# A change to a kernel

A Trainium2 kernel in Tile. Each change is traced through the code before it is run; then its result is given, and at the end why.

## The inputs

From the reference program:

~~~python
D_MODEL = 1024
BATCH = 1
SEQ = 1024
DEPTH = 1
DEC_BATCH = 8
DEC_SEQ = 16
PAST_LEN = 1024
CHUNK = 64
HEAD_DIM = 64
N_HEADS = D_MODEL // HEAD_DIM
N_HEADS_SB = N_HEADS // 2
N_HEADS_CB = N_HEADS - N_HEADS_SB
W_SB = N_HEADS_SB * HEAD_DIM
W_CB = N_HEADS_CB * HEAD_DIM
MIX_WIDTH = W_SB + W_CB
BAND_CHUNKS = 8
BAND = BAND_CHUNKS * CHUNK
REL_MAX = 128
D_FF = -(-8 * D_MODEL // (3 * 256)) * 256
PLE_DIM = 256
QBLOCK = 128
EPS = 1e-6
kernel_name = "hymba_stickbreak_chunkband_stream_step"
_drawn_inputs = setup_inputs
def setup_inputs(seed: int = 0) -> dict:
    key = jax.random.key(seed)
    ks = jax.random.split(key, 24)
    n = jax.random.normal
    f = jnp.float32
    lb = min(BAND, PAST_LEN)
    return {
        "x_prompt": n(ks[0], (BATCH, SEQ, D_MODEL), f),
        "x_sample": n(ks[1], (DEC_BATCH, DEC_SEQ, D_MODEL), f),
        "p_prompt": n(ks[2], (DEPTH, BATCH, SEQ, PLE_DIM), f),
        "p_sample": n(ks[3], (DEPTH, DEC_BATCH, DEC_SEQ, PLE_DIM), f),
        "cache_sb_k": n(ks[4], (DEPTH, DEC_BATCH, PAST_LEN, N_HEADS_SB, HEAD_DIM), f),
        "cache_sb_v": n(ks[5], (DEPTH, DEC_BATCH, PAST_LEN, N_HEADS_SB, HEAD_DIM), f),
        "cache_cb_k": n(ks[6], (DEPTH, DEC_BATCH, lb, N_HEADS_CB, HEAD_DIM), f),
        "cache_cb_v": n(ks[7], (DEPTH, DEC_BATCH, lb, N_HEADS_CB, HEAD_DIM), f),
        "g_mix": 1.0 + 0.05 * n(ks[8], (DEPTH, D_MODEL), f),
        "w_in": n(ks[9], (DEPTH, D_MODEL, 3 * MIX_WIDTH), f) * D_MODEL ** -0.5,
        "rel_table": 0.5 * n(ks[10], (DEPTH, 2 * REL_MAX + 1, N_HEADS_CB), f),
        "g_out_sb": 1.0 + 0.05 * n(ks[11], (DEPTH, W_SB), f),
        "g_out_cb": 1.0 + 0.05 * n(ks[12], (DEPTH, W_CB), f),
        "w_out": n(ks[13], (DEPTH, MIX_WIDTH, D_MODEL), f) * MIX_WIDTH ** -0.5,
        "g_ffn": 1.0 + 0.05 * n(ks[14], (DEPTH, D_MODEL), f),
        "w_gate": n(ks[15], (DEPTH, D_MODEL, D_FF), f) * D_MODEL ** -0.5,
        "w_up": n(ks[16], (DEPTH, D_MODEL, D_FF), f) * D_MODEL ** -0.5,
        "w_down": n(ks[17], (DEPTH, D_FF, D_MODEL), f) * D_FF ** -0.5,
        "g_ple": 1.0 + 0.05 * n(ks[18], (DEPTH, D_MODEL), f),
        "w_ple_gate": n(ks[19], (DEPTH, D_MODEL, D_MODEL), f) * D_MODEL ** -0.5,
        "w_ple_proj": n(ks[20], (DEPTH, PLE_DIM, D_MODEL), f) * PLE_DIM ** -0.5,
        "g_final": 1.0 + 0.05 * n(ks[21], (D_MODEL,), f),
    }
def setup_inputs(seed=0):
    import zlib
    import numpy as np
    out = dict(_drawn_inputs(seed))
    spreads = {}
    factors = {'g_ple': 21.545}
    for name, (base, spread) in spreads.items():
        noise = np.random.default_rng([zlib.crc32(name.encode()), seed]).standard_normal(out[name].shape)
        drawn = base * np.exp(spread * noise) if base else spread * noise
        out[name] = __import__('jax').numpy.asarray(drawn.astype(out[name].dtype))
    for name, factor in factors.items():
        out[name] = (out[name] * factor).astype(out[name].dtype)
    return out
~~~

## The kernel

This version passes the check below.

~~~python
from contextlib import ExitStack
from itertools import zip_longest
import numpy as np
import concourse.bacc as _bacc
import concourse.bass as bass
import concourse.tile as tile
from concourse import mybir
from concourse._compat import with_exitstack
from concourse.bass_utils import run_bass_kernel_spmd as _run
from concourse.masks import make_identity
F32 = mybir.dt.float32
F32R = mybir.dt.float32r
BF16 = mybir.dt.bfloat16
AF = mybir.ActivationFunctionType
ALU = mybir.AluOpType
AX = mybir.AxisListType
PSUM = bass.MemoryType.PSUM
DRAM = bass.MemoryType.DRAM
P = 128
D = 1024
KT = 8
NP = 8
NT = 9
HD = 64
DFF = 2816
EPS = 1e-6
NEG = -1e30
def interleave(main, side, ratio):
    due = 0.0
    for _ in main:
        due += ratio
        while due >= 1.0:
            due -= 1.0
            if next(side, "end") == "end":
                due = float("-inf")
    for _ in side:
        pass
@with_exitstack
def tile_hymba_step(
    ctx: ExitStack,
    tc: tile.TileContext,
    x_prompt: bass.AP,
    x_sample: bass.AP,
    p_prompt: bass.AP,
    p_sample: bass.AP,
    cache_sb_k: bass.AP,
    cache_sb_v: bass.AP,
    cache_cb_k: bass.AP,
    cache_cb_v: bass.AP,
    g_mix: bass.AP,
    w_in: bass.AP,
    rel: bass.AP,
    rel_new: bass.AP,
    g_out_sb: bass.AP,
    g_out_cb: bass.AP,
    w_out: bass.AP,
    g_ffn: bass.AP,
    w_gate: bass.AP,
    w_up: bass.AP,
    w_down: bass.AP,
    g_ple: bass.AP,
    w_ple_gate: bass.AP,
    w_ple_proj: bass.AP,
    g_final: bass.AP,
    consts: bass.AP,
    y_prompt: bass.AP,
    y_sample: bass.AP,
    sb_k_p: bass.AP,
    sb_v_p: bass.AP,
    cb_k_p: bass.AP,
    cb_v_p: bass.AP,
    sb_k_s: bass.AP,
    sb_v_s: bass.AP,
    cb_k_s: bass.AP,
    cb_v_s: bass.AP,
):
    nc = tc.nc
    V, A, G, T = nc.vector, nc.scalar, nc.gpsimd, nc.tensor
    cst = ctx.enter_context(tc.tile_pool(name="cst", bufs=1))
    dram = ctx.enter_context(tc.tile_pool(name="dram", bufs=1, space=DRAM))
    ident = cst.tile([P, P], F32, name="ident")
    make_identity(nc, ident)
    identb = cst.tile([P, P], BF16, name="identb")
    V.tensor_copy(identb, ident)
    maskb = cst.tile([P, P], BF16, name="maskb")
    G.memset(maskb, 0.0)
    G.affine_select(out=maskb, in_=maskb, pattern=[[-1, P]], compare_op=ALU.is_ge, fill=NEG, base=-1,
                    channel_multiplier=1)
    nhalf = cst.tile([P, 16], F32, name="nhalf")
    V.memset(nhalf, -0.5)
    twice = cst.tile([P, HD], F32, name="twice")
    V.tensor_copy(twice[0:HD], ident[0:HD, 0:HD])
    V.tensor_copy(twice[HD:P], ident[HD:P, HD:P])
    g_out = cst.tile([P, KT], F32, name="g_out")
    zero = cst.tile([P, P], F32, name="zero")
    V.memset(zero, 0.0)
    x_tok = [x_prompt[0, t * P : (t + 1) * P, :] for t in range(NP)] + [x_sample.rearrange("b i d -> (b i) d")]
    p_tok = [p_prompt[0, 0, t * P : (t + 1) * P, :] for t in range(NP)] + [
        p_sample[0].rearrange("b i d -> (b i) d")
    ]
    y_tok = [y_prompt[0, t * P : (t + 1) * P, :] for t in range(NP)] + [y_sample.rearrange("b i d -> (b i) d")]
    def mm3(out, ah, al, bh, bl, start, stop):
        T.matmul(out, lhsT=ah, rhs=bh, start=start, stop=False)
        T.matmul(out, lhsT=ah, rhs=bl, start=False, stop=False)
        T.matmul(out, lhsT=al, rhs=bh, start=False, stop=stop)
    def sub(eng, out, a, hi):
        eng.tensor_tensor(out, a, hi.bitcast(F32), op=ALU.subtract)
    def rstd_of(pool, ss, n, scale, tag):
        r = pool.tile([P, n], F32, name="r_" + tag, tag="r_" + tag)
        V.tensor_scalar(r[:, :n], ss, scale, EPS, op0=ALU.mult, op1=ALU.add)
        G.tensor_tensor(r[:, :n], r[:, :n], nhalf[:, :n], op=ALU.pow)
        return r
    def load_row(pool, src, tag):
        t_ = pool.tile([P, D], F32, name="row_" + tag, tag=tag)
        nc.sync.dma_start(t_, src.broadcast_to([P, D]))
        return t_
    class Chunks:
        def __init__(self, pool, pre, width, raws, pairs):
            self.pool, self.pre, self.width, self.raws, self.pairs = pool, pre, width, raws, pairs
        def raw(self, src, k, n):
            r = self.pool.tile([P, self.width], F32, name=self.pre + "raw", tag=self.pre + "raw", bufs=self.raws)
            v = r[:, : k * n].rearrange("p (k n) -> p k n", k=k)
            nc.sync.dma_start(v, src)
            return v
        def pair(self, k, n):
            out = []
            for part in ("hi", "lo"):
                t_ = self.pool.tile([P, self.width], F32R, name=self.pre + part, tag=self.pre + part, bufs=self.pairs)
                out.append(t_[:, : k * n].rearrange("p (k n) -> p k n", k=k))
            return out
        def parts(self, v, k, n, cuts, eng=None):
            h, l = self.pair(k, n)
            s = k // cuts
            for i in range(cuts):
                o = slice(i * s, (i + 1) * s)
                A.copy(h[:, o], v[:, o])
                sub(eng or G, l[:, o], v[:, o], h[:, o])
            return h, l
        def load(self, src, k, n, cuts=2):
            return self.parts(self.raw(src, k, n), k, n, cuts)
    def cols(w, c, n=256):
        return w[:, c * n : (c + 1) * n].rearrange("(k p) c -> p k c", p=P)
    class Transposed:
        def __init__(self):
            self.t = [[[None, None] for g in range(3)] for n in "hl"]
        def add(self, pool, half, name):
            for n in range(2):
                for g in range(3):
                    self.t[n][g][half] = pool.tile([P, KT // 2, 384], F32R, name=f"{name}{'hl'[n]}{g}{half}")
        def rows(self, g, k):
            return [self.t[n][g][k // 4][:, k % 4] for n in range(2)]
        def tok(self, t, k):
            g, o = divmod(t, 3)
            return [v[:, o * P : (o + 1) * P] for v in self.rows(g, k)]
        def dst(self, t, half):
            g, o = divmod(t, 3)
            return [self.t[n][g][half][:, :, o * P : (o + 1) * P] for n in range(2)]
    def transposed(pst, h, hT, t):
        for half in range(2):
            dh, dl = hT.dst(t, half)
            pt = pst.tile([P, 512], F32, name="pt", tag="T")
            for j in range(4):
                c = (half * 4 + j) * P
                T.transpose(pt[:, j * P : (j + 1) * P], h[:, c : c + P], ident)
            pv = pt.rearrange("p (k n) -> p k n", k=4)
            A.copy(dh, pv)
            sub(V, dl, pv, dh)
    def normed(pool, x, g_row, t, bufs=2):
        h = pool.tile([P, D], F32, name="hrow", tag="hrow", bufs=bufs)
        ss = pool.tile([P, 1], F32, name="ss", tag="ss")
        A.activation(h, x, AF.Square, accum_out=ss)
        r = rstd_of(pool, ss, 1, 1.0 / D, "n")
        V.scalar_tensor_tensor(h, x, r[:, 0:1], g_row, op0=ALU.mult, op1=ALU.mult)
        return h
    qkT = [[[dram.tile([4, P, NT * P], F32, name=f"{nm}T{g}{n}") for n in "hl"] for nm in "qk"] for g in range(2)]
    vhl = [dram.tile([2, NT * P, 512], F32, name=f"v{g}") for g in range(2)]
    mixp = [dram.tile([NP * P, P], F32, name=f"mixp{i}") for i in range(8)]
    proj = dram.tile([NT * P, D], F32, name="proj")
    mixs = [dram.tile([8 * P, HD], F32, name=f"mixs{i}") for i in range(2)]
    kv_prompt = {(0, 1): sb_k_p, (0, 2): sb_v_p, (1, 1): cb_k_p, (1, 2): cb_v_p}
    kv_sample = {(0, 1): sb_k_s, (0, 2): sb_v_s, (1, 1): cb_k_s, (1, 2): cb_v_s}
    def qkv_group(grp, ch, hT, stg, pso, pst):
        def parts(n, src, scale=1.0):
            hl = [stg.tile([P, 384], F32R, name=f"st{x}", tag=f"st{x}")[:, :n] for x in "hl"]
            if scale == 1.0:
                A.copy(hl[0], src)
                sub(V, hl[1], src, hl[0])
            else:
                A.activation(hl[0], src, AF.Copy, scale=scale)
                V.scalar_tensor_tensor(hl[1], src, scale, hl[0].bitcast(F32), op0=ALU.mult, op1=ALU.subtract)
            return [x.bitcast(F32) for x in hl]
        def transposed_out(w, c, g, hl):
            for x in range(2):
                nc.sync.dma_start(qkT[grp][w][x][c, :, g * 384 : (g + 1) * 384], hl[x])
        order = [(w, c) for w in (0, 1, 2) for c in range(2)]
        for i, (w, c) in enumerate(order):
                if i == 0:
                    nxt = ch.load(cols(w_in[0], (grp * 3 + w) * 2 + c), KT, 256, 4)
                wh, wl = nxt
                if i + 1 < len(order):
                    w2, c2 = order[i + 1]
                    nxt = ch.load(cols(w_in[0], (grp * 3 + w2) * 2 + c2), KT, 256, 2)
                if w == 0:
                    for pr in range(2):
                        m = slice(pr * P, (pr + 1) * P)
                        for g in range(3):
                            ps = pso.tile([P, 384], F32, name="ps", tag="O")
                            for k in range(KT):
                                mm3(ps, wh[:, k, m], wl[:, k, m], *hT.rows(g, k), k == 0, k == KT - 1)
                            transposed_out(0, c * 2 + pr, g, parts(384, ps, HD**-0.5))
                            yield
                    continue
                for g in range(3):
                    st = stg.tile([P, 3, 256], F32, name="st", tag="st", bufs=2)
                    for o in range(3):
                        ps = pso.tile([P, 256], F32, name="ps", tag="O")
                        for k in range(KT):
                            mm3(ps, *hT.tok(g * 3 + o, k), wh[:, k], wl[:, k], k == 0, k == KT - 1)
                        (V.tensor_copy if o % 2 else A.copy)(st[:, o], ps)
                        if o < 2:
                            yield
                    if w == 1:
                        for pr in range(2):
                            pt = pst.tile([P, 384], F32, name="pt", tag="T")
                            for o in range(3):
                                T.transpose(pt[:, o * P : (o + 1) * P], st[:, o, pr * P : (pr + 1) * P], ident)
                            transposed_out(1, c * 2 + pr, g, parts(384, pt))
                    else:
                        sv = stg.tile([P, 12, 2, HD], F32R, name="sv", tag="sv", bufs=1)
                        flat = st.rearrange("p t (h d) -> p (t h) d", d=HD)
                        A.copy(sv[:, :, 0, :], flat)
                        sub(G, sv[:, :, 1, :], flat, sv[:, :, 0, :])
                        nc.sync.dma_start(
                            vhl[grp][c, g * 384 : (g + 1) * 384, :].rearrange("(t p) n -> p t n", p=P),
                            sv.bitcast(F32).rearrange("p (t h) x d -> p t (h x d)", t=3),
                        )
                    first = 4 if grp else 0
                    ts_ = [t for t in range(g * 3, g * 3 + 3) if first <= t < NP]
                    if ts_:
                        lo, hi = ts_[0], ts_[-1] + 1
                        nc.sync.dma_start(
                            kv_prompt[grp, w][0, 0, (lo - first) * P : (hi - first) * P, c * 4 : c * 4 + 4, :]
                            .rearrange("(t p) h d -> p t (h d)", p=P),
                            st[:, lo - g * 3 : hi - g * 3],
                        )
                    if g == 2:
                        nc.sync.dma_start(
                            kv_sample[grp, w][0, :, :, c * 4 : c * 4 + 4, :].rearrange("b i h d -> (b i) (h d)"),
                            st[:, 2],
                        )
                    yield
    def decode(ch, dk):
        sel = dk.tile([P, 2, P], F32, name="sel")
        nc.sync.dma_start(sel, consts[:, 0:256].rearrange("p (a b) -> p a b", a=2))
        causal = dk.tile([P, 16], F32, name="causal")
        nc.sync.dma_start(causal, consts[:, 256:272])
        bias = dk.tile([P, 528], F32, name="bias")
        nc.sync.dma_start(bias, rel_new)
        new = {}
        def sample(grp, what):
            if what == "v":
                t_ = dk.tile([P, 2, 4, 2, HD], F32R, name="sv")
                nc.sync.dma_start(t_.bitcast(F32).rearrange("p c h x d -> p c (h x d)"),
                                  vhl[grp][:, NP * P :, :].rearrange("c p n -> p c n"))
                new[grp, what] = [t_[:, :, :, x, :] for x in range(2)]
                return
            for x in range(2):
                t_ = dk.tile([P, 4, P], F32R, name=f"s{what}{x}", tag=f"s{what}{x}")
                nc.sync.dma_start(t_.bitcast(F32), qkT[grp]["qk".index(what)][x][:, :, NP * P :].rearrange("c p n -> p c n"))
                new.setdefault((grp, what), []).append(t_)
        for what in "qk":
            sample(0, what)
        qbd = []
        for i in range(2):
            pair = [dk.tile([P, 4, P], F32R, name=f"qbd{i}{j}") for j in range(2)]
            for t_ in pair:
                G.tensor_copy(t_, zero.unsqueeze(1).broadcast_to([P, 4, P]))
            qbd.append(pair)
        yield
        nkc = [4, 2]
        batch = [{"grp": grp, "b": b} for grp in range(2) for b in range(8)]
        seq = []
        for n in range(17):
            ks = [("k", n, c) for c in range(nkc[batch[n]["grp"]])] if n < 16 else []
            vs = [("v", n - 1, c) for c in range(nkc[batch[n - 1]["grp"]])] if n else []
            for pieces in zip_longest(ks, vs):
                seq += [x for x in pieces if x]
        raws, split = {}, {}
        def fetch(i):
            kind, n, c = seq[i]
            grp, b = batch[n]["grp"], batch[n]["b"]
            src = ((cache_sb_k, cache_cb_k) if kind == "k" else (cache_sb_v, cache_cb_v))[grp]
            src = src[0, b, c * 256 : (c + 1) * 256]
            raws[i] = ch.raw(src.rearrange("(n p) h d -> p n (h d)", p=P), 2, 512)
        def prepare(i):
            kind, n, c = seq[i]
            st, raw = batch[n], raws.pop(i)
            grp, b = st["grp"], st["b"]
            last = c == nkc[grp] - 1
            if kind == "v":
                h, l = ch.parts(raw, 2, 512, 1)
                own = [st["wn"]] if last else []
                split[i] = h, l, flip([st["w"][:, n * P : (n + 1) * P] for n in (2 * c, 2 * c + 1)] + own)
                return
            if c == 0:
                qT = new[grp, "q"]
                q = st["q"] = qbd[n % 2]
                for part in range(2):
                    for half in range(2):
                        s = slice(half * 64, half * 64 + 64)
                        flat = q[part].rearrange("p a b -> p (a b)")[s]
                        dst = bass.AP(
                            tensor=flat.tensor,
                            offset=flat[:, half * 16 : half * 16 + 1].offset,
                            ap=[flat.ap[0], [160, 4], [1, 16]],
                        )
                        G.tensor_copy(dst, qT[part][s, :, b * 16 : b * 16 + 16].bitcast(F32))
                st["w"] = dk.tile([P, nkc[grp] * 256 + 16], F32, name="wdec", tag="w", bufs=2)
                st["mx"] = None
            nk = 272 if last else 256
            kh, kl = ch.pair(4, nk)
            for m in range(2):
                pt = ps["d"].tile([P, 512], F32, name="pt", tag="T")
                for pr in range(4):
                    T.transpose(pt[:, pr * P : (pr + 1) * P], raw[:, m, pr * P : (pr + 1) * P], ident)
                pv = pt.rearrange("p (k n) -> p k n", k=4)
                A.copy(kh[:, :, m * P : (m + 1) * P], pv)
                sub(V, kl[:, :, m * P : (m + 1) * P], pv, kh[:, :, m * P : (m + 1) * P])
            if last:
                kT = new[grp, "k"]
                G.tensor_copy(kh[:, :, 256:272], kT[0][:, :, b * 16 : b * 16 + 16].bitcast(F32))
                G.tensor_copy(kl[:, :, 256:272], kT[1][:, :, b * 16 : b * 16 + 16].bitcast(F32))
                if n == 7:
                    sample(1, "q")
                    sample(1, "k")
            split[i] = kh, kl, None
        def flip(srcs):
            pt = ps["d"].tile([P, 512], F32, name="pt", tag="T")
            for i, src in enumerate(srcs):
                T.transpose(pt[:, i * P : (i + 1) * P], src, ident)
            wt = dk.tile([P, 3, 2, P], F32R, name="wt", tag="wt", bufs=2)[:, : len(srcs)]
            wv = wt.rearrange("p n q (h x i) -> p (n q h) x i", h=4, x=2)
            pv = pt[:, : len(srcs) * P].rearrange("p (m i) -> p m i", i=16)
            A.copy(wv[:, :, 0, :], pv)
            sub(V, wv[:, :, 1, :], pv, wv[:, :, 0, :])
            return wt
        def scores(st, c, kh, kl):
            grp = st["grp"]
            nk = 272 if c == nkc[grp] - 1 else 256
            q, w = st["q"], st["w"][:, c * 256 : c * 256 + nk]
            sc = ps["s"].tile([P, 512], F32, name="sdec", tag="S")[:, :nk]
            for pr in range(4):
                mm3(sc, q[0][:, pr], q[1][:, pr], kh[:, pr], kl[:, pr], pr == 0, pr == 3)
            if grp == 0:
                A.activation(w, sc, AF.Sigmoid)
            else:
                mx = dk.tile([P, 1], F32, name="mx", tag="mx", bufs=4)
                V.tensor_tensor_reduce(w, sc, bias[:, c * 256 : c * 256 + nk], 1.0,
                                       -3e38 if st["mx"] is None else st["mx"], ALU.add, ALU.max, accum_out=mx)
                st["mx"] = mx
        def weights(st):
            n_old = nkc[st["grp"]] * 256
            n_all = n_old + 16
            if st["grp"] == 0:
                w = st["w"]
                G.tensor_tensor(w[:, n_old:], w[:, n_old:], causal, op=ALU.mult)
                keep = dk.tile([P, n_all], F32, name="keep", tag="keep", bufs=1)
                G.tensor_scalar(keep, w, -1.0, 1.0, op0=ALU.mult, op1=ALU.add)
                rev = keep[:, ::-1]
                V.tensor_tensor_scan(rev, rev, zero[:, 0:1].to_broadcast([P, n_all]), 1.0, op0=ALU.mult, op1=ALU.add)
                V.tensor_tensor(w[:, : n_all - 1], w[:, : n_all - 1], keep[:, 1:], op=ALU.mult)
                st["rs"] = None
            else:
                w, mx = st["w"], st["mx"]
                sm = dk.tile([P, 1], F32, name="sm", tag="sm", bufs=2)
                rs = dk.tile([P, 1], F32, name="rs", tag="rs", bufs=2)
                V.tensor_scalar(mx, mx, -1.0, None, op0=ALU.mult)
                A.activation(w, w, AF.Exp, bias=mx, accum_out=sm)
                V.reciprocal(rs, sm)
                st["rs"] = rs
            wn = dk.tile([P, P], F32, name="wn", tag="wn", bufs=2)
            G.tensor_copy(wn, zero[:, :P])
            b = st["b"]
            G.tensor_copy(wn[:, b * 16 : b * 16 + 16], st["w"][:, n_old:])
            st["wn"] = wn
        def outputs(st, c, vh, vl, wt):
            if c == 0:
                st["acc"] = ps["a"].tile([P, 2, 256], F32, name="acc", tag="A")
            acc, last = st["acc"], nkc[st["grp"]] - 1
            def add(wt_, vh_, vl_, first, last):
                for q in range(2):
                    s = wt_[:, q]
                    T.matmul(acc[:, q], lhsT=s, rhs=vh_[:, q], start=(first and q == 0), stop=False)
                    T.matmul(acc[:, q], lhsT=s, rhs=vl_[:, q], start=False, stop=(last and q == 1))
            for n in range(2):
                add(wt[:, n], *[v[:, n].rearrange("p (q c) -> p q c", q=2) for v in (vh, vl)], c == 0 and n == 0, False)
            if c == last:
                if st["b"] == 0:
                    sample(st["grp"], "v")
                add(wt[:, 2], *new[st["grp"], "v"], False, True)
        def finish(st):
            b, acc = st["b"], st["acc"]
            own = dk.tile([P, 2, 64], F32, name="own", tag="own", bufs=2)
            av = acc.rearrange("p q (h d) -> p q h d", h=4)
            for h in range(4):
                s = slice(h * 32, h * 32 + 32)
                (V.tensor_copy if h % 2 else A.copy)(own[s], av[s, :, h, :])
            po = ps["d"].tile([P, 64], F32, name="po", tag="T")
            for q in range(2):
                T.matmul(po, lhsT=sel[:, q], rhs=own[:, q], start=(q == 0), stop=(q == 1))
            ss = dk.tile([P, 1], F32, name="ssd", tag="ssd", bufs=2)
            on = dk.tile([P, 64], F32, name="on", tag="on", bufs=2)
            ow = dk.tile([P, 64], F32, name="ow", tag="ow", bufs=2)
            if st["rs"] is not None:
                V.tensor_scalar(on, po, st["rs"], None, op0=ALU.mult)
            else:
                V.tensor_copy(on, po)
            A.activation(ow, on, AF.Square, accum_out=ss)
            r = rstd_of(dk, ss, 1, 1.0 / HD, "d")
            V.tensor_scalar(ow, on, r[:, 0:1], None, op0=ALU.mult)
            nc.sync.dma_start(mixs[st["grp"]][b * P : (b + 1) * P, :], ow)
        fetch(0)
        fetch(1)
        prepare(0)
        for i, (kind, n, c) in enumerate(seq):
            if i + 2 < len(seq):
                fetch(i + 2)
            late = i + 1 < len(seq) and seq[i + 1][2] == 0 and kind == "k"
            if i + 1 < len(seq) and not late:
                prepare(i + 1)
            h, l, wt = split.pop(i)
            if kind == "k":
                scores(batch[n], c, h, l)
                if c == nkc[batch[n]["grp"]] - 1:
                    weights(batch[n])
            else:
                outputs(batch[n], c, h, l, wt)
                if c == nkc[batch[n]["grp"]] - 1:
                    finish(batch[n])
            if late:
                prepare(i + 1)
            yield
    def attention(ap_, ps, lag):
        def prepare(p8):
            grp, pr = divmod(p8, 4)
            st = {"pr": pr, "grp": grp}
            if grp:
                st["rs"] = ap_.tile([P, NP, 2], F32, name="rsum", tag="rsum", bufs=2)
            return st
        def head(st, hh):
            grp, pr = st["grp"], st["pr"]
            hs = slice(hh * 64, hh * 64 + 64)
            (qh, ql), (kh, kl) = [[qkT[grp][w][x][pr] for x in range(2)] for w in range(2)]
            hd = {}
            for nm, parts in (("qq", (ql, qh) if hh else (qh, ql)), ("kkh", (kh, kh))):
                t_ = ap_.tile([P, D], F32R, name=nm, tag=nm, bufs=2)
                for i in range(2):
                    nc.sync.dma_start(t_[i * 64 : i * 64 + 64].bitcast(F32), parts[i][hs, :D])
                hd[nm] = t_
            if hh == 0:
                st["kl"] = ap_.tile([P, D], F32R, name="kl", tag="kl", bufs=2)
                nc.sync.dma_start(st["kl"].bitcast(F32), kl[:, :D])
            hd["kl"], hd["qh"] = st["kl"][hs], hd["qq"][hs]
            vv = ap_.tile([P, NP, 2, HD], F32R, name="vv", tag="vv", bufs=2)
            hc = ((pr % 2) * 2 + hh) * P
            nc.sync.dma_start(
                vv.bitcast(F32).rearrange("p t x d -> p t (x d)"),
                vhl[grp][pr // 2, : NP * P, hc : hc + P].rearrange("(t p) n -> p t n", p=P),
            )
            hd["v"] = vv
            if st["grp"]:
                toep = ap_.tile([P, D], F32, name="toep", tag="keepa", bufs=3)[:, :640]
                nc.sync.dma_start(toep, rel[st["pr"] * 2 + hh])
                G.memset(toep[0:64, 576:640], NEG)
                G.memset(toep[64:128, 0:64], NEG)
                hd["toep"] = toep
            st[hh] = hd
        def scores(st, hh, t):
            grp, hd = st["grp"], st[hh]
            kb0 = max(0, t - 4) if grp else 0
            n = (t + 1 - kb0) * P
            w = ap_.tile([P, D], F32, name="w", tag="wa", bufs=lag + 1)[:, :n]
            cut = {5: 384, 6: 512, 7: 512, 8: 512}.get(n // P, n)
            qs = slice(t * P, (t + 1) * P)
            mx = None
            for lo, hi in ((0, cut), (cut, n)):
                if lo == hi:
                    break
                sc = ps["s"].tile([P, 512], F32, name="S", tag="S")[:, : hi - lo]
                kc = slice(kb0 * P + lo, kb0 * P + hi)
                diag = not grp and hi == n
                T.matmul(sc, lhsT=hd["qq"][:, qs], rhs=hd["kkh"][:, kc], start=True, stop=False)
                T.matmul(sc, lhsT=hd["qh"][:, qs], rhs=hd["kl"][:, kc], start=False, stop=not diag)
                if diag:
                    T.matmul(sc[:, hi - lo - P :], lhsT=identb, rhs=maskb, start=False, stop=True)
                if not grp:
                    A.activation(w[:, lo:hi], sc, AF.Sigmoid)
                else:
                    m = ap_.tile([P, 1], F32, name="mxp", tag="mxp", bufs=6)
                    V.tensor_tensor_reduce(w[:, lo:hi], sc, hd["toep"][:, 640 - n + lo : 640 - n + hi], 1.0,
                                           -3e38 if mx is None else mx, ALU.add, ALU.max, accum_out=m)
                    mx = m
            if not grp:
                keep = ap_.tile([P, D], F32, name="keep", tag="keepa", bufs=3)[:, :n]
                V.tensor_scalar(keep, w, -1.0, 1.0, op0=ALU.mult, op1=ALU.add)
                rev = keep[:, ::-1]
                V.tensor_tensor_scan(rev, rev, zero[:, 0:1].to_broadcast([P, n]), 1.0, op0=ALU.mult, op1=ALU.add)
                G.tensor_tensor(w[:, : n - 1], w[:, : n - 1], keep[:, 1:], op=ALU.mult)
            else:
                V.tensor_scalar(mx, mx, -1.0, None, op0=ALU.mult)
                A.activation(w, w, AF.Exp, bias=mx, accum_out=st["rs"][:, t, hh : hh + 1])
            return w
        def flip(st, hh, t, w):
            grp = st["grp"]
            g = t // 2
            kb0 = max(0, t - 4) if grp else 0
            base = max(0, 2 * g - 4) if grp else 0
            if t % 2 == 0:
                st["wt"] = [ap_.tile([P, 8, 256], F32R, name=f"wt{n}", tag=f"wta{n}", bufs=2) for n in "hl"]
            wth, wtl = st["wt"]
            nb = t + 1 - kb0
            for c0 in range(0, nb, 4):
                c1 = min(c0 + 4, nb)
                pt = ps["t"].tile([P, 512], F32, name="pt", tag="T")
                for c in range(c0, c1):
                    T.transpose(pt[:, (c - c0) * P : (c - c0 + 1) * P], w[:, c * P : (c + 1) * P], ident)
                pv = pt[:, : (c1 - c0) * P].rearrange("p (k n) -> p k n", n=P)
                ks = slice(kb0 + c0 - base, kb0 + c1 - base)
                qs = slice((t % 2) * P, (t % 2) * P + P)
                A.copy(wth[:, ks, qs], pv)
                sub(V, wtl[:, ks, qs], pv, wth[:, ks, qs])
            return st["wt"]
        def outputs(st, hh, g, wt):
            wth, wtl = wt
            grp = st["grp"]
            og, gq = divmod(g, 2)
            base = max(0, 2 * g - 4) if grp else 0
            nkb = 2 * g + 2 - base
            if gq == 0:
                st["po"] = ps["o"].tile([P, 512], F32, name="po", tag="O")
            po = st["po"]
            order = [2 * g] + [kb for kb in range(base, 2 * g + 2) if kb != 2 * g]
            for i, kb in enumerate(order):
                c0, c1 = 0, 256
                if kb == 2 * g + 1:
                    c0 = P
                if grp and kb == 2 * g - 4:
                    c1 = P
                vs = st[hh]["v"][:, kb].rearrange("p a d -> p (a d)")
                dst = po[:, gq * 256 + c0 : gq * 256 + c1]
                T.matmul(dst, lhsT=vs, rhs=wth[:, kb - base, c0:c1], start=(i == 0), stop=False)
                T.matmul(dst, lhsT=vs, rhs=wtl[:, kb - base, c0:c1], start=False, stop=(i == nkb - 1))
            if gq == 1:
                ob = ap_.tile([P, 512], F32, name="ob", tag="ob", bufs=3)
                A.copy(ob, po)
                st.setdefault(("ob", hh), []).append(ob)
        def finish(st, hh):
            pr, grp = st["pr"], st["grp"]
            pt = ps["t"].tile([P, 512], F32, name="pt", tag="T")
            for og, ob in enumerate(st.pop(("ob", hh))):
                for j in range(4):
                    o = (og * 4 + j) * HD
                    T.matmul(pt[:, o : o + HD], lhsT=ob[:, j * P : (j + 1) * P], rhs=twice, start=True, stop=True)
            osb = ap_.tile([P, NP, HD], F32, name="osb", tag="osb", bufs=1)
            A.copy(osb.rearrange("p t d -> p (t d)"), pt)
            sq = ap_.tile([P, NP, HD], F32, name="sq", tag="sq", bufs=1)
            A.activation(sq, osb, AF.Square)
            ss = ap_.tile([P, NP], F32, name="sso", tag="sso", bufs=2)
            V.tensor_reduce(ss, sq, axis=AX.X, op=ALU.add)
            if grp:
                rs = st["rs"][:, :, hh]
                V.reciprocal(rs, rs)
                V.tensor_tensor(ss, ss, rs, op=ALU.mult)
                V.tensor_tensor(ss, ss, rs, op=ALU.mult)
                r = rstd_of(ap_, ss, NP, 1.0 / HD, "o")
                G.tensor_tensor(r, r, rs, op=ALU.mult)
            else:
                r = rstd_of(ap_, ss, NP, 1.0 / HD, "o")
            if hh == 0:
                st["on"] = ap_.tile([P, NP, P], F32, name="on", tag="on", bufs=1)
            on = st["on"]
            G.tensor_tensor(on[:, :, hh * HD : hh * HD + HD], osb, r.unsqueeze(2).broadcast_to([P, NP, HD]), op=ALU.mult)
            if hh == 1:
                nc.sync.dma_start(mixp[grp * 4 + pr][:, :].rearrange("(t p) c -> p t c", p=P), on)
        def run(p8s):
            units = [(pr, hh, t) for pr in p8s for hh in range(2) for t in range(NP)]
            ws, wts = {}, {}
            for i in range(len(units) + lag + 2 + 2):
                if i < len(units):
                    pr, hh, t = units[i]
                    if t == 3:
                        if hh == 0:
                            head(st[pr], 1)
                        elif pr < 7:
                            st[pr + 1] = prepare(pr + 1)
                            head(st[pr + 1], 0)
                    ws[i] = scores(st[pr], hh, t)
                j = i - lag
                if 0 <= j < len(units):
                    pr, hh, t = units[j]
                    wts[j] = flip(st[pr], hh, t, ws.pop(j))
                k = j - 1
                if 0 <= k < len(units):
                    pr, hh, t = units[k]
                    wt = wts.pop(k)
                    if t % 2:
                        outputs(st[pr], hh, t // 2, wt)
                m = k - 2
                if 0 <= m < len(units) and units[m][2] == NP - 1:
                    finish(st[units[m][0]], units[m][1])
                yield
        st = {0: prepare(0)}
        head(st[0], 0)
        return run
    left, right = ExitStack(), ExitStack()
    ps = {}
    def pool(stack, name, side, bufs=1):
        return stack.enter_context(tc.tile_pool(name=name, bufs=bufs, side=side, reuse_waits="tile"))
    def banks(stack, side, **n):
        for k, m in n.items():
            ps[k] = stack.enter_context(
                tc.tile_pool(name=f"ps_{k}_{len(pool_names)}", bufs=m, space=PSUM, side=side, reuse_waits="tile")
            )
            pool_names.append(k)
    pool_names = []
    def advance(main, side, ratio, steps=None):
        due, n = 0.0, 0
        while steps is None or n < steps:
            if next(main, "end") == "end":
                break
            n += 1
            due += ratio
            while due >= 1.0:
                due -= 1.0
                next(side, None)
        return n
    banks(right, "right", d=2, a=1)
    banks(left, "left", t=2, o=2, s=1)
    ch = Chunks(pool(left, "w1", "left"), "w", 2048, 1, 2)
    hp = pool(left, "h1", "left")
    stg = pool(left, "stg", "left", 2)
    hT = Transposed()
    hT.add(hp, 0, "hT")
    hT.add(hp, 1, "hT")
    with tc.tile_pool(name="x1", bufs=2, side="right") as xp:
        for t in range(NT):
            x = xp.tile([P, D], F32, name="x", tag="x", bufs=4)
            nc.sync.dma_start(x, x_tok[t])
            if t == 0:
                g_row = load_row(xp, g_mix[0:1, :], "grow")
            transposed(ps["t"], normed(xp, x, g_row, t, 3), hT, t)
    for i, g in enumerate((g_out_sb, g_out_cb)):
        nc.sync.dma_start(g_out[:, i * 4 : i * 4 + 4], g.rearrange("o (k p) -> p (o k)", p=P))
    first = qkv_group(0, ch, hT, stg, ps["o"], ps["t"])
    for _ in range(32):
        next(first)
    dstack = ExitStack()
    dp = pool(dstack, "dA", "right")
    dec = decode(Chunks(dp, "d", 1088, 2, 2), dp)
    advance(first, dec, 0.6)
    advance(qkv_group(1, ch, hT, stg, ps["o"], ps["t"]), dec, 0.9)
    left.close()
    banks(left, "left", s=2, t=2, o=1)
    at = pool(left, "at", "left")
    att = attention(at, ps, 3)(range(8))
    pstack = ExitStack()
    pp = pool(pstack, "pp", "left", 2)
    def embed():
        wc = Chunks(pp, "p", 1024, 1, 2)
        wj = [wc.load(w_ple_proj[0][:, c * 512 : c * 512 + 512].rearrange("(k p) c -> p k c", p=P), 2, 512)
              for c in range(2)]
        for t in range(NT):
            pn = pp.tile([P, 256], F32, name="pn", tag="pn")
            nc.sync.dma_start(pn, p_tok[t])
            pt = ps["t"].tile([P, 512], F32, name="pt", tag="T")
            for j in range(2):
                T.transpose(pt[:, j * P : (j + 1) * P], pn[:, j * P : (j + 1) * P], ident)
            pT = [pp.tile([P, 2, P], F32R, name=f"pT{n}", tag=f"pT{n}") for n in "hl"]
            pv = pt[:, :256].rearrange("p (k n) -> p k n", k=2)
            A.copy(pT[0], pv)
            sub(V, pT[1], pv, pT[0])
            for c in range(2):
                ps_ = ps["s"].tile([P, 512], F32, name="pj", tag="S")
                for k in range(2):
                    mm3(ps_, pT[0][:, k], pT[1][:, k], wj[c][0][:, k], wj[c][1][:, k], k == 0, k == 1)
                o = pp.tile([P, 512], F32, name="pjo", tag="pjo", bufs=1)
                A.copy(o, ps_)
                nc.sync.dma_start(proj[t * P : (t + 1) * P, c * 512 : c * 512 + 512], o)
                yield
    def both(a, b, start, ratio):
        due = 0.0
        for n, _ in enumerate(a):
            yield
            if n < start:
                continue
            due += ratio
            while due >= 1.0:
                due -= 1.0
                next(b, None)
    pj = embed()
    advance(both(att, pj, 4, 0.5), dec, 0.4, 4 * 2 * NP)
    for _ in pj:
        pass
    pstack.close()
    advance(att, dec, 0.7, 48)
    for _ in dec:
        pass
    dstack.close()
    right.close()
    hT = Transposed()
    hT.add(pool(ctx, "h3", "right"), 0, "hU")
    xr = pool(ctx, "xr", "right")
    x1 = [xr.tile([P, D], F32, name=f"x1_{t}") for t in range(NT)]
    mp = pool(dstack, "mp", "right", 2)
    wp = Chunks(pool(dstack, "wA", "right"), "w", 1024, 1, 2)
    banks(dstack, "right", m=2)
    ms = [None]
    def mix(k):
        if k % 4 == 0:
            ms[0] = mp.tile([P, 512], F32, name="ms", tag="ms", bufs=1)
            for b in range(8):
                nc.sync.dma_start(ms[0][b * 16 : b * 16 + 16, :].rearrange("p (h d) -> p h d", h=8),
                                  mixs[k // 4][b * P : (b + 1) * P, :].rearrange("(h i) d -> i h d", h=8))
        for g in range(3):
            n = min(3, NP - g * 3)
            m = mp.tile([P, 3, P], F32, name="mixn", tag="mixn", bufs=3)
            nc.sync.dma_start(m[:, :n], mixp[k][g * 384 : g * 384 + n * P, :].rearrange("(t p) c -> p t c", p=P))
            pt = ps["m"].tile([P, 384], F32, name="pt", tag="M")
            for o in range(3):
                t = g * 3 + o
                src = m[:, o] if t < NP else ms[0][:, (k % 4) * P : (k % 4 + 1) * P]
                T.transpose(pt[:, o * P : (o + 1) * P], src, ident)
            h, l = hT.rows(g, k)
            gk = g_out[:, k : k + 1]
            A.activation(h, pt, AF.Copy, scale=gk)
            V.scalar_tensor_tensor(l, pt, gk, h.bitcast(F32), op0=ALU.mult, op1=ALU.subtract)
            yield
    def half_out():
        for k in range(4):
            yield from mix(k)
        for c in range(4):
            wh, wl = wp.load(w_out[0, :512, c * 256 : (c + 1) * 256].rearrange("(k p) c -> p k c", p=P), 4, 256)
            for t in range(NT):
                if c == 0:
                    nc.sync.dma_start(x1[t], x_tok[t])
                acc = ps["m"].tile([P, 256], F32, name="acc", tag="M")
                for k in range(4):
                    mm3(acc, *hT.tok(t, k), wh[:, k], wl[:, k], k == 0, k == 3)
                xs = x1[t][:, c * 256 : (c + 1) * 256]
                V.tensor_tensor(xs, xs, acc, op=ALU.add)
                yield
    side = half_out()
    advance(att, side, 1.5)
    left.close()
    hT.add(pool(ctx, "h3b", "left"), 1, "hU")
    gr = pool(ctx, "gr", "left")
    lstack = ExitStack()
    p3 = pool(lstack, "ph3", "left", 2)
    wo = Chunks(p3, "o", 1024, 1, 4)
    w_b = [
        wo.parts(wo.raw(w_out[0, 512:, c * 256 : c * 256 + 256].rearrange("(k p) c -> p k c", p=P), 4, 256), 4, 256, 1, V)
        for c in range(4)
    ]
    for k in range(4, 8):
        for _ in mix(k):
            next(side, None)
    for _ in side:
        pass
    dstack.close()
    ch = Chunks(pool(ctx, "w3", "right"), "w", 2048, 2, 2)
    ps_o = ctx.enter_context(tc.tile_pool(name="p3o", bufs=4, space=PSUM, reuse_waits="tile"))
    ps_t = ctx.enter_context(tc.tile_pool(name="p3t", bufs=2, space=PSUM, reuse_waits="tile"))
    g_row = load_row(gr, g_ffn[0:1, :], "grow")
    nxt = ch.load(cols(w_gate[0], 0), KT, 256)
    for t in range(NT):
        for half in range(2):
            acc = ps_o.tile([P, 512], F32, name="acc", tag="O")
            for c in range(2):
                wh, wl = w_b[half * 2 + c]
                for k in range(4):
                    mm3(acc[:, c * 256 : c * 256 + 256], *hT.tok(t, 4 + k), wh[:, k], wl[:, k], k == 0, k == 3)
            xs = x1[t][:, half * 512 : half * 512 + 512]
            V.tensor_tensor(xs, xs, acc, op=ALU.add)
        transposed(ps_t, normed(p3, x1[t], g_row, t), hT, t)
    lstack.close()
    with tc.tile_pool(name="ph4", bufs=2) as p4:
        def gated(cf, w, sg, ready=None):
            wh, wl = ready or ch.load(cols((w_gate, w_up)[w][0], cf), KT, 256)
            if w == 0:
                out = (p4.tile([P, 2, NT * P], F32, name="sg", tag="sg", bufs=1),)
            else:
                out = tuple(p4.tile([P, 2, NT * P], F32R, name=f"act{n}", tag=f"act{n}", bufs=1) for n in "hl")
            for f, g in ((0, 0), (0, 1), (1, 0), (1, 1), (0, 2), (1, 2)):
                    ps = ps_o.tile([P, 384], F32, name="ps", tag="O")
                    for k in range(KT):
                        mm3(ps, wh[:, k, f * P : (f + 1) * P], wl[:, k, f * P : (f + 1) * P], *hT.rows(g, k),
                            k == 0, k == KT - 1)
                    s = slice(g * 384, (g + 1) * 384)
                    t_ = p4.tile([P, 384], F32, name="tmp", tag="tmp")
                    if w == 0:
                        A.activation(t_, ps, AF.Sigmoid)
                        V.tensor_tensor(out[0][:, f, s], t_, ps, op=ALU.mult)
                    else:
                        V.tensor_tensor(t_, sg[:, f, s], ps, op=ALU.mult)
                        A.copy(out[0][:, f, s], t_)
                        sub(G, out[1][:, f, s], t_, out[0][:, f, s])
            return out
        def down(cf, act, last=None):
            wh, wl = ch.load(w_down[0, cf * 256 : (cf + 1) * 256, :].rearrange("(f p) c -> p f c", p=P), 2, D)
            for t in range(NT):
                s = slice(t * P, (t + 1) * P)
                for half in range(2):
                    o = slice(half * 512, half * 512 + 512)
                    ps = ps_o.tile([P, 512], F32, name="ps", tag="O")
                    for f in range(2):
                        mm3(ps, act[0][:, f, s], act[1][:, f, s], wh[:, f, o], wl[:, f, o], f == 0, f == 1)
                    V.tensor_tensor(x1[t][:, o], x1[t][:, o], ps, op=ALU.add)
                if last:
                    last(t)
        ncf = DFF // 256
        act = None
        for cf in range(ncf + 1):
            sg = gated(cf, 0, None, nxt if cf == 0 else None)[0] if cf < ncf else None
            if act is not None:
                if cf == ncf:
                    g_row = load_row(gr, g_ple[0:1, :], "grow")
                    down(cf - 1, act, lambda t: transposed(ps_t, normed(p4, x1[t], g_row, t), hT, t))
                else:
                    down(cf - 1, act)
            if cf < ncf:
                act = gated(cf, 1, sg)
    with tc.tile_pool(name="ph5", bufs=2) as p5:
        gf_row = load_row(gr, g_final[0:1, :], "grow")
        for c in range(4):
            wh, wl = ch.load(cols(w_ple_gate[0], c), KT, 256, 2)
            o = slice(c * 256, (c + 1) * 256)
            for t in range(NT):
                pj = p5.tile([P, 256], F32, name="pj", tag="pj", bufs=4)
                nc.sync.dma_start(pj, proj[t * P : (t + 1) * P, o])
                ps = ps_o.tile([P, 256], F32, name="ps", tag="O")
                for k in range(KT):
                    mm3(ps, *hT.tok(t, k), wh[:, k], wl[:, k], k == 0, k == KT - 1)
                sg = p5.tile([P, 256], F32, name="sgp", tag="sgp")
                A.activation(sg, ps, AF.Sigmoid)
                V.tensor_tensor(sg, sg, pj, op=ALU.mult)
                G.tensor_tensor(x1[t][:, o], x1[t][:, o], sg, op=ALU.add)
                if c == 3:
                    nc.sync.dma_start(y_tok[t], normed(p5, x1[t], gf_row, t))
INPUTS = (
    "x_prompt", "x_sample", "p_prompt", "p_sample", "cache_sb_k", "cache_sb_v", "cache_cb_k", "cache_cb_v",
    "g_mix", "w_in", "rel_table", "g_out_sb", "g_out_cb", "w_out", "g_ffn", "w_gate", "w_up", "w_down",
    "g_ple", "w_ple_gate", "w_ple_proj", "g_final",
)
OUT_SHAPES = (
    (1, 1024, 1024), (8, 16, 1024),
    (1, 1, 1024, 8, 64), (1, 1, 1024, 8, 64), (1, 1, 512, 8, 64), (1, 1, 512, 8, 64),
    (1, 8, 16, 8, 64), (1, 8, 16, 8, 64), (1, 8, 16, 8, 64), (1, 8, 16, 8, 64),
)
def _consts():
    c = np.zeros((P, 272), np.float32)
    for h in range(4):
        for x in range(2):
            for i in range(16):
                for q in range(2):
                    c[h * 32 + x * 16 + i, q * P + (q * 4 + h) * 16 + i] = 1.0
    for h in range(8):
        for i in range(16):
            c[h * 16 + i, 256 : 256 + i] = 1.0
    return c
def kernel(**inputs):
    arrays = {}
    for n in INPUTS:
        a = np.ascontiguousarray(np.asarray(inputs[n]))
        if n == "rel_table":
            a = np.pad(a[0, ::-1, :].T, ((0, 0), (639 - 128, 0)), mode="edge")
            a = np.ascontiguousarray(np.lib.stride_tricks.sliding_window_view(a, 640, axis=1)[:, 127::-1])
        elif n == "g_final":
            a = a.reshape(1, D)
        arrays[n] = a
        if n == "rel_table":
            arrays["rel_new"] = np.ascontiguousarray(a[:, :16, :528].reshape(P, 528))
    arrays["consts"] = _consts()
    nc = _bacc.Bacc("TRN2", target_bir_lowering=False, num_devices=1)
    aps = {
        n: nc.dram_tensor(f"in_{n}", a.shape, mybir.dt.from_np(a.dtype), kind="ExternalInput").ap()
        for n, a in arrays.items()
    }
    outs = [
        nc.dram_tensor(f"out_{i}", s, F32, kind="ExternalOutput").ap() for i, s in enumerate(OUT_SHAPES)
    ]
    with tile.TileContext(nc, schedule_with_timeline_sim=True) as tc:
        tile_hymba_step(tc, *aps.values(), *outs)
    r = _run(nc, [{f"in_{n}": a for n, a in arrays.items()}], core_ids=[0])
    return tuple(r.results[0][f"out_{i}"] for i in range(len(OUT_SHAPES)))
~~~

## The check

Each version is built for the chip and then run in the instruction-level simulator with its race detector on. The run must end, and the outputs must be finite and agree with the reference within bounds. A version can fail by a data race, a semaphore race, a deadlock, NaN or inf, wrong values, a read of memory that it has not written, or a refusal by the build. The simulator fills memory that was never written with NaN and refuses most reads of bytes that still belong to an earlier tile. Tile gives a tile its slot at its first write; tiles of one tag take their slots in the order in which the code first writes them, while other ready work may be reordered; a deadlock over slots is found when the kernel is built. The race detector takes semaphore waits and drains, with what follows from them, as order. Queue order serves between TensorE's matmuls and transposes, except in the row-tile case below; on another engine it does not order a compute instruction's write after an earlier compute instruction's read, whatever the distance. It also counts as data races, when nothing orders them, two engines on one PSUM bank and 32-partition quadrant, reads included; two matmuls from different row tiles of one tiling mode into one bank and quadrant; and two Pool instructions in which different Q7 cores both read or both write the same 16 partitions, the cores being counted from each operand's start partition. A wait on an engine's compute instruction covers its earlier compute instructions. Most reads of SBUF or PSUM bytes last written under another tensor's name are refused, padding included.

## Change 1, to the kernel above

~~~diff
--- before.py
+++ after.py
@@ -25,6 +25,7 @@
 DFF = 2816
 EPS = 1e-6
 NEG = -1e30
+N0, R0, R1, R2, R3 = 32, 0.5, 1.25, 0.4, 0.7
 def interleave(main, side, ratio):
     due = 0.0
     for _ in main:
@@ -192,7 +193,7 @@
         def transposed_out(w, c, g, hl):
             for x in range(2):
                 nc.sync.dma_start(qkT[grp][w][x][c, :, g * 384 : (g + 1) * 384], hl[x])
-        order = [(w, c) for w in (0, 1, 2) for c in range(2)]
+        order = [(w, c) for w in (1, 0, 2) for c in range(2)]
         for i, (w, c) in enumerate(order):
                 if i == 0:
                     nxt = ch.load(cols(w_in[0], (grp * 3 + w) * 2 + c), KT, 256, 4)
@@ -649,16 +650,16 @@
             if t == 0:
                 g_row = load_row(xp, g_mix[0:1, :], "grow")
             transposed(ps["t"], normed(xp, x, g_row, t, 3), hT, t)
-    for i, g in enumerate((g_out_sb, g_out_cb)):
-        nc.sync.dma_start(g_out[:, i * 4 : i * 4 + 4], g.rearrange("o (k p) -> p (o k)", p=P))
     first = qkv_group(0, ch, hT, stg, ps["o"], ps["t"])
-    for _ in range(32):
+    for _ in range(N0):
         next(first)
     dstack = ExitStack()
     dp = pool(dstack, "dA", "right")
     dec = decode(Chunks(dp, "d", 1088, 2, 2), dp)
-    advance(first, dec, 0.6)
-    advance(qkv_group(1, ch, hT, stg, ps["o"], ps["t"]), dec, 0.9)
+    advance(first, dec, R0)
+    for i, g in enumerate((g_out_sb, g_out_cb)):
+        nc.sync.dma_start(g_out[:, i * 4 : i * 4 + 4], g.rearrange("o (k p) -> p (o k)", p=P))
+    advance(qkv_group(1, ch, hT, stg, ps["o"], ps["t"]), dec, R1)
     left.close()
     banks(left, "left", s=2, t=2, o=1)
     at = pool(left, "at", "left")
@@ -698,11 +699,11 @@
                 due -= 1.0
                 next(b, None)
     pj = embed()
-    advance(both(att, pj, 4, 0.5), dec, 0.4, 4 * 2 * NP)
+    advance(both(att, pj, 4, 0.5), dec, R2, 4 * 2 * NP)
     for _ in pj:
         pass
     pstack.close()
-    advance(att, dec, 0.7, 48)
+    advance(att, dec, R3, 48)
     for _ in dec:
         pass
     dstack.close()
~~~

### Trace

**Step 1. The hunks in order.**
- Constants: `N0, R0, R1, R2, R3 = 32, 0.5, 1.25, 0.4, 0.7` at module level. Names only.
- `order`: w runs 1, 0, 2 instead of 0, 1, 2. It touches the use of `w_in` columns, the first writes of `st`, `sth`/`stl`, the PSUM tags "O" and "T", and the writes of `qkT`.
- The two `g_out` loads move from before group 0 to between the two `advance` calls. SBUF tile `g_out` [128, 8], SP queue.
- `advance(first, dec, ...)` goes from 0.6 to 0.5; the group 1 call from 0.9 to 1.25.
- R2 and R3 keep 0.4 and 0.7.

**Step 2. New names.** N0 to R3 are plain module globals. Inside `tile_hymba_step` there is no local N0, R0, R1, R2 or R3 that shadows them (`r`, `rs` and `right` differ). They resolve.

**Step 3. The new order inside `qkv_group`.** Does the prefetch pick the weights that the body uses? At i=0, (w,c)=(1,0): the load takes column block (grp*3+1)*2+0. `w2, c2 = order[i + 1]` gives (1,1), then (0,0), (0,1), (2,0), (2,1). The next trip's `wh, wl = nxt` carries exactly those. Each body branch tests `w` itself, not `i`, so the layout follows the weight. `pairs=2` holds the current pair and the prefetched one, as there is at most one prefetch outstanding.

Does K first need anything from Q? The w==1 branch reads `hT.tok`, written by all nine trips of the x loop before the generator starts, and `ident`. It writes `qkT[grp][1]`, `kv_prompt` and `kv_sample`, none of which depends on Q. The Q branch reads `hT.rows` and writes `qkT[grp][0]`. Destinations are disjoint, and each is still written once. Values do not change.

**Step 4. Yield counts.** K: 2 c × 3 g × (2 + 1) = 18. Q: 2 c × 2 pr × 3 g = 12. V: 18. Total 48. After 32 `next(first)` the generator stands at 18 + 12 + 2, so Q and K of group 0 are issued with their DMAs, including the sample columns 1024 to 1151 of g=2. The first `next(dec)` calls `sample(0, "q")` and `sample(0, "k")`, reading `[:, :, NP * P :]`. Both sources are written earlier in the code, so Tile's tracking has the write to wait on. Had N0 been below 30, Q would be unwritten; 32 clears it by two.

**Step 5. How far `dec` runs in group 0, and the V sample.** Remaining yields: 16. At 0.5 each this gives 8 calls of `dec`. Call 1 ends at the set-up yield; call m handles i = m − 2. So i reaches 6. `seq`: (k,0,0..3) at 0 to 3, then from 4 on k and v alternate: (k,1,0)=4, (v,0,0)=5, up to (v,0,3)=11. `sample(0, "v")` sits in `outputs` at c == last for b == 0, so at i=11, call 13. That falls in group 1, after all 48 yields of group 0. `vhl[0]` is complete for both c by then.

**Step 6. Group 1 at 1.25: does `dec` overtake its producer?** After main yield j, floor(1.25 j) calls have been made, on top of 8. For group 0 batches from n=1 on, (k,n,3) has index 4 + 8(n−1) + 6, so (k,7,3)=58. `prepare(58)` runs while i=57 is handled, which is call 59, the 51st of this phase. 1.25 j ≥ 51 needs j = 41. Group 1's Q and K end at j = 30. `sample(1, "q")` and `sample(1, "k")` therefore read DRAM written by j = 30. Previously this happened in the attention phase; now it happens inside group 1, with eleven yields to spare.

The end of the phase: 48 × 1.25 = 60 calls, 68 in all, so i = 66. From n=8: (k,8,0)=60, (v,7,0)=61, (k,8,1)=62, (v,7,1..3)=63..65, (k,9,0)=66, (v,8,0)=67, (k,9,1)=68, (v,8,1)=69. `sample(1, "v")` comes at i=69, call 71, which is in the attention phase, when `vhl[1]` is fully written. A margin of three calls, but in code order that is enough.

**Step 7. Slots of the sample tiles.** Tags `sq0` to `sk1` have one slot in pool "dA". The second use must wait for the readers of the first. The last readers of group 0's K are the two `G.tensor_copy(kh[:, :, 256:272], ...)` of n=7, just above `if n == 7`. Q's last is in `prepare` of (k,7,0), index 52. Nothing later reads `new[0, "q"]` or `new[0, "k"]`, so the release exists before the new write and no cycle arises. The order within `dec` itself is untouched: `w` with two slots, `wn`, `acc` and `split` see the same sequence.

**Step 8. PSUM across the phases.** Up to `left.close()`, `dec` uses d, a, s and the main stream o, t: 2+1+2+2+1 = 8 banks. `scores` evaluates `ps["s"]` at each call and drains its `sc` in the same call, so no tile of the old s pool survives into the pool rebound by `banks(left, "left", s=2, t=2, o=1)`. `acc` lives in pool a on the right, which stays open. Stopping at i=66 rather than 50 does not carry a left tile over. With s shared later, each user allocates and drains inside one call.

**Step 9. The end of `dec`.** `seq` has 4 + 56 + 6 + 28 + 2 = 96 entries, so 97 calls. 68 + 25 (64 × 0.4) = 93; the next `advance` exhausts it, and `next(side, None)` tolerates that. `for _ in dec` then does nothing, and `dstack.close()` follows completed work.

**Step 10. Space.** The same tiles and widths in the same pools. Group 1's `mx`, `sm`, `rs` now appear while w1, h1 and stg are open. Left: 40960 + 73728 + 18432 = 133120 bytes. dA comes to about 71840 and cst about 1888. That is about 206850 of the about 208 KiB that the Trainium skill's SBUF page gives as usable; the new three are a few hundred bytes at most and belong to a pool already open there.

**Step 11. `g_out`.** Its only readers are `A.activation(h, pt, AF.Copy, scale=gk)` and the following V instruction in `mix`, after attention is well under way. The load still precedes them in the code, under the same tile.

**Step 12. Pool instructions.** `qbd` is zeroed over 128 partitions and then written from partition 64, so different Q7 cores write the same bytes. The GPSIMD page of the Trainium skill asks for a semaphore wait where a Pool instruction reads partitions that a different core wrote in the preceding one; this pair is a write after a write. The two accesses keep their relative order, and Tile tracks the write after write; whether the wait is emitted is not on the printed lines. The changed interleaving only alters what stands between them.

**Step 13. Weighing.** No read precedes its writer, no slot cycle appears, and the values are the same. The riskiest new access is `sample(1, "q")` inside group 1, closed by call 51 falling at yield 41 against Q's last write at yield 30. What remains is the schedule-dependent residue of step 12 and slot order. The forecast is a pass.

Verdict before the run: it passes the check (chance of passing: 88 in 100).

### Result

The version passed the check.

## Why change 1 passed

A near version produced NaN or inf:

~~~text
NonfiniteError: qT1h_84 has 32768 nan elements, 50%
~~~

From that version to this one:

~~~diff
--- before.py
+++ after.py
@@ -26,5 +26,5 @@
 EPS = 1e-6
 NEG = -1e30
-N0, R0, R1, R2, R3 = 32, 0.5, 2.0, 0.4, 0.7
+N0, R0, R1, R2, R3 = 32, 0.5, 1.25, 0.4, 0.7
 def interleave(main, side, ratio):
     due = 0.0
~~~

The weak place is `sample(1, "q")`, called in `prepare` at `n == 7`. It loads `qkT[1][0]` columns from `NP * P` on. The trace's call 59 prepares index 58; eight calls come from group 0, so it is call 51 of the group 1 `advance`.

With R1 = 1.25 that call follows main yield 41 (41 × 1.25 = 51.25). Group 1's K takes 18 yields and Q 12, so both are written by yield 30. The line that keeps this right is `N0, R0, R1, R2, R3 = 32, 0.5, 1.25, 0.4, 0.7`, used by `advance(..., dec, R1)`.

At R1 = 2.0 the call comes after yield 26, when eight Q yields are done. Sample columns (g = 2) exist for pieces 0 and 1; piece 2 has only g = 0 and 1, piece 3 nothing. The load covers 4 × 128 × 128 = 65536 elements, and half is 32768: the message's "32768 nan elements, 50%" in `qT1h`.

The deciding rule comes from the code and the message: Tile orders a read after writes issued earlier in the code, and a float read of DRAM that was never written before it, because its write is issued later, finds the simulator's NaN.

On a chip. No chip run of this version is shown, and a pass in the simulator leaves that open.

The trace in hindsight. One sentence of step 4 is false: that with N0 below 30 Q would be unwritten, and that 32 clears it by two. At R0 = 0.5 `advance(first, dec, R0)` steps `first` twice before its first `next(side, None)`, so the first call of `dec` follows yield 34: the margin is four, and N0 = 28 would still have Q written. The verdict does not hang on it. Step 6 decided the case: call 51 at yield 41 against the last Q write at yield 30, eleven yields apart. Recounted, its other figures hold: 60 calls in the phase, 68 in all, i = 66, and `sample(1, "v")` at call 71. Step 4's count for N0 (18 + 12 + 2) and step 9's 97 calls also hold.

Step 12 left the Tile wait between the zeroing of `qbd` and the later Pool copies to unprinted lines; the run reported no race there, which settles that doubt for the simulator only. Step 10's total, close to the limit, is settled by the build succeeding.

To carry over. When a change retunes how fast one generator is driven against another that writes its DRAM input, count the yield of the last producing write and the call that issues the first read, and check that the write comes earlier in the code.
